# A change to a kernel

A Trainium2 kernel in raw Bass. Each change is traced through the code before it is run; then its result is given, and at the end why.

## The inputs

From the reference program:

~~~python
D_MODEL = 1024
BATCH = 1
SEQ = 512
DEPTH = 2
DEC_BATCH = 8
DEC_SEQ = 8
PAST_LEN = 256
PAGE_SIZE = 128
EPS = 1e-6
DN_HEADS = 4
DN_HEAD_DIM = 128
DN_WIDTH = DN_HEADS * DN_HEAD_DIM
CONV_WIDTH = 4
DN_CHUNK = 64
SWA_GROUPS = ((128, 1), (512, 4), (2048, 16))
N_SWA_GROUPS = len(SWA_GROUPS)
SWA_HEADS = 4
SWA_HEAD_DIM = 64
SWA_WIDTH = N_SWA_GROUPS * SWA_HEADS * SWA_HEAD_DIM
SWA_OUT = SWA_HEADS * SWA_HEAD_DIM
SWA_BLOCK = 128
ROPE_THETA = 10000.0
POOL_WINDOWS = (2, 4, 8, 16)
N_POOL_GROUPS = len(POOL_WINDOWS)
POOL_GROUP = 384
POOL_WIDTH = N_POOL_GROUPS * POOL_GROUP
POOL_BUF = max(POOL_WINDOWS) - 1
N_BRANCH = 3
IN_SIZES = (3 * DN_WIDTH, DN_WIDTH, DN_HEADS, DN_HEADS, 3 * SWA_WIDTH, POOL_WIDTH, N_BRANCH * D_MODEL)
IN_COLS = sum(IN_SIZES)
PEER_KEYS = 128
PEER_EXPERTS = PEER_KEYS * PEER_KEYS
PEER_HEADS = 8
PEER_TOPK = 16
PEER_DKEY = 256
PEER_BLOCK = 128
kernel_name = "hybrid_deltanet_dilated_pool_peer_step"
~~~

The reference program's inputs, by name, type and shape:

~~~text
x_prompt: float32 [1, 512, 1024]
x_sample: float32 [8, 8, 1024]
state_delta: float32 [2, 8, 4, 128, 128]
state_conv: float32 [2, 8, 3, 1536]
cache_win0: float32 [2, 8, 128, 2, 4, 64]
cache_win1: float32 [2, 8, 256, 2, 4, 64]
cache_win2: float32 [2, 8, 256, 2, 4, 64]
state_pool: float32 [2, 8, 15, 1536]
norm_mix: float32 [2, 1024]
w_in: float32 [2, 1024, 8968]
conv_w: float32 [2, 4, 1536]
a_log: float32 [2, 4]
dt_bias: float32 [2, 4]
dn_norm: float32 [2, 128]
w_pool: float32 [2, 4, 384, 384]
pool_scale: float32 [2, 1536]
w_branch: float32 [2, 2304, 1024]
w_out: float32 [2, 1024, 1024]
norm_ffn: float32 [2, 1024]
peer_query: float32 [2, 1024, 2048]
peer_subkeys: float32 [2, 2, 128, 128]
peer_up: float32 [2, 16384, 1024]
peer_down: float32 [2, 16384, 1024]
norm_final: float32 [1024]
~~~

## The kernel

This version passes the check below. Parts that the changes do not touch are left out, as marked.

~~~python
import itertools
import math
import numpy as np
from contextlib import ExitStack
import concourse.bass as bass
from concourse import mybir
F32 = mybir.dt.float32
U32 = mybir.dt.uint32
ALU = mybir.AluOpType
ACT = mybir.ActivationFunctionType
AX = mybir.AxisListType
D = 1024
DEPTH = 2
SEQ, NB, NT = 512, 8, 8
PAST = 256
# ... lines 16 to 19 left out
GROUPS = ((128, 1), (512, 4), (2048, 16))
SLOTS, SD = 4, 64
SW = len(GROUPS) * SLOTS * SD
POOLS = (2, 4, 8, 16)
PG = 384
PW = len(POOLS) * PG
PBUF = max(POOLS) - 1
C_Z, C_AB, C_B = QKV, QKV + 512, QKV + 512 + 2 * H
C_U = C_B + 3 * SW
C_G = C_U + PW
# ... lines 30 to 32 left out
NQ = PH * 2
P = 128
TILES = 5
KT = D // P
NS = NB * NT
TOK = SEQ + NS
HALF = TOK // 2
# ... lines 40 to 57 left out
def constants():
# ... lines 59 to 97 left out
    first = 32 * (token % 32 // NT) + token % NT
# ... lines 99 to 102 left out
class Semaphores:
    def __init__(self, make, keep, mixing, experts):
        self.loaded = make("loaded")
        self.loaded2 = make("loaded2")
# ... lines 107 to 111 left out
        self.stored = mixing("stored")
# ... lines 113 to 119 left out
        self.act_a = make("act_a")
# ... lines 121 to 124 left out
        self.dve_a = make("dve_a")
# ... lines 126 to 131 left out
        self.copied = make("copied")
        self.summed = make("summed")
        self.squared = make("squared")
        self.mean_in = make("mean_in")
        self.rooted = make("rooted")
        self.normed = make("normed")
# ... lines 138 to 143 stand in the diff
        self.next_gamma = experts("next_gamma")
        self.next_squared = experts("next_squared")
        self.next_mean = experts("next_mean")
# ... lines 147 to 211 left out
AT_MIX, AT_LATE, AT_WORK = 0, 8192, 16384
AT_OC = AT_WORK + 16384
class Room:
    def __init__(self, nc, at, end):
        self.nc, self.at, self.end = nc, at, end
# ... lines 217 to 223 left out
class Link:
    def __init__(self, eng, sem):
        self.eng, self.sem, self.n, self.base = eng, sem, 0, 0
    def __call__(self, ins):
        ins.then_inc(self.sem, 1)
        self.n += 1
        self.eng.wait_ge(self.sem, self.base + self.n)
# ... lines 231 to 235 left out
def table(g, name, rows=P):
    o, n = CONST[name]
    return g.consts[0:rows, o:o + n]
def ident(g, rows=P):
    return table(g, "ident", rows)[:, 0:rows]
def layer(ap, l):
    names = " ".join(f"d{i}" for i in range(len(ap.shape) - 1))
    first = names.split(" ")[0]
    return ap[bass.ds(l, 1)].rearrange(f"a {names} -> (a {first}) {names[len(first) + 1:]}")
# ... lines 245 to 247 left out
def clear_other_set(pool, g):
    for first, last in g.runs[1 - g.turn]:
        pool.sem_clear(range(first, last + 1))
def clear_single(pool, runs):
    for first, last in runs:
        pool.sem_clear(range(first, last + 1))
IDENT_AT = CONST["ident"][0]
def opening(nc, g, t, places):
    s = g.s
    sb = places.inner.above()
    rows = sb("rows", [P, TILES, D])
    gam, junk, ss = sb("gam", [P, D]), sb("junk", [P, D]), sb("ss", [P, 8])
    known = slice(IDENT_AT, IDENT_AT + P)
    rest = [slice(a, b) for a, b in ((0, IDENT_AT), (IDENT_AT + P, N_CONST)) if b > a]
    assert CONST["ident"][1] == P and len(rest) == 1
    with nc.Block() as block:
# ... lines 264 to 272 left out
        def _(pool):
            nc.gpsimd.memset(g.ones[:], 1.0).then_inc(s.filled, 1)
            nc.gpsimd.memset(g.before[:], 0.0).then_inc(s.filled, 1)
            pool.wait_ge(s.filled, 2)
        @block.scalar
        def _(act):
            act.dma_start(gam[:], t["norm_mix"][bass.ds(0, 1)].broadcast_to([P, D])).then_inc(s.loaded2, 16)
            act.dma_start(g.consts[:, known], t["consts"][:, known]).then_inc(s.loaded, 16)
            def turned(n):
                act.wait_ge(s.turned, n + 1)
                nc.scalar.copy(g.hT[:, 0:4, cols(n)], g.ps[:, 2 * (n % 2), :].rearrange("p (k c) -> p k c", k=4)[:, :, 0:ROWS[n]]
                               ).then_inc(s.act_a, 1)
# ... lines 285 to 332 left out
def project(nc, g, pe, u, weights, rhs, nk, done, free_a, free_b):
    if u >= BANKS_A:
        pe.wait_ge(free_a, u - BANKS_A + 1)
    if u >= BANKS_B:
        pe.wait_ge(free_b, 2 * (u - BANKS_B + 1))
    for k in range(nk):
        nc.tensor.matmul(part_a(g, u), weights(k), rhs(k)[:, 0:HALF], start=k == 0, stop=k == nk - 1)
        last = nc.tensor.matmul(part_b(g, u), weights(k), rhs(k)[:, HALF:TOK], start=k == 0, stop=k == nk - 1)
    last.then_inc(done, 1)
# ... lines 342 to 358 left out
def slab_ready(eng, g, i, ahead=0):
# ... lines 360 to 365 left out
EXT = CONV - 1 + SEQ + NB * (CONV - 1 + NT)
EXT_S = CONV - 1 + SEQ
class DeltaPlaces:
    def __init__(self, g, t, l):
        sb = g.space(AT_LATE)
        self.zT, self.cc = sb("zT", [P, 4, TOK]), sb("cc", [P, 12, TOK])
        self.vecs, self.ab = sb("vecs", [P, 64]), sb("ab", [P, TILES, 8])
        self.heads, self.gb = sb("heads", [P, 8]), sb("gb", [P, TILES, 8])
        self.inner, self.chunks = sb.above(), sb.above()
        self.ring = self.inner("ring", [P, 2, 4096])
        self.slabs = [layer(t["in_delta"], l)[i] for i in range(4)]
# ... lines 377 to 384 left out
def delta_in(nc, g, t, o, l, zT, cc, vecs, ab, heads, ring, slabs, sb):
    s = g.s
    ext, tail = sb("ext", [P, 12, EXT]), sb("tail", [P, 12, 27])
# ... lines 388 to 536 left out
BY_DVE = 4
def delta_chunks(nc, g, t, o, l, zT, cc, vecs, ab, heads, gb, sb, slab):
# ... lines 539 to 554 left out
    units = [unit for step in steps for unit in step]
# ... lines 556 to 566 left out
    def before(unit, among):
# ... lines 568 to 570 left out
    copied = lambda u: (s.rows_copied, u + 1) if u < BY_DVE else (s.act_e, u - BY_DVE + 1)
# ... lines 572 to 794 left out
    with nc.Block() as block:
# ... lines 796 to 929 left out
        def _(pool):
# ... lines 931 to 937 left out
            def decayed(h):
                k = 16 + h * NB
                nc.gpsimd.tensor_tensor(st[:, h], st[:, h], bc(lastg[:, k:k + NB], 2, HD), ALU.mult).then_inc(s.st_scaled, 1)
# ... lines 941 to 952 left out
        def _(act):
            link = Link(act, s.link_act)
            def turned_w(n):
                act.wait_ge(s.summed, n + 1)
                r = ROWS[n]
                nc.scalar.mul(wT[:, n * 512:n * 512 + H * r], g.ps[:, n % 2, 0:H * r], -1.0).then_inc(s.act_a, 1)
# ... lines 959 to 973 left out
            for half in range(2):
                nc.scalar.copy(carried_rows[:, half], g.ps[:, sample_bank[half], :]).then_inc(s.act_b, 1)
# ... lines 976 to 978 left out
            for half in range(2):
                nc.scalar.copy(query_rows[:, half], g.ps[:, sample_bank[half], :]).then_inc(s.act_b, 1)
            act.wait_ge(s.pe_b, 3)
            nc.scalar.copy(sample_new, bank(6, NS, HD)).then_inc(s.act_b, 1)
# ... lines 983 to 1071 left out
                                                   ).then_inc(s.out_done, 1)
    next_semaphores(g)
GATE_UNITS = 3 * KT
# ... lines 1075 to 1112 stand in the diff
            last = nc.tensor.matmul(g.ps[:, bank, 0:c.stop - c.start], self.ring[:, i % GATE_RING, k, :], hT[:, k, c],
                                    start=k == 0, stop=k == KT - 1)
        last.then_inc(s.gate_sum, 1)
    def copy(self, act, v, bank=7):
# ... lines 1117 to 1123 stand in the diff
AT_VALUES, AT_SLAB = AT_LATE + 1536, AT_LATE + 4608
AT_CACHES = AT_WORK + 10368
AT_PROMPT = AT_WORK + 22000
def window_slab(t, l, i):
    return layer(t["in_win"], l)[i]
def window_stage(nc, g, t, o, l, slots, slab):
    late, sb = g.space(AT_LATE), g.space(AT_WORK)
    vals_s, qkT_s = late("vals_s", [P, SW]), late("qkT_s", [P, 12, NS])
    vals = g.space(AT_VALUES)("vals", [P, 4, SW])
    gates = Gates(nc, g, t, RUN_OF[l], sb("gate_ring", [P, GATE_RING, KT, P]), sb("gate_out", [P, GATE_OUT, TOK]), l,
# ... lines 1134 to 1147 left out
def store_rows(eng, o, l, kv, rows, done):
    heads2 = lambda ap: ap.rearrange("b t v h d -> b t v (h d)")
    count = 0
    for i in range(3):
        for n in range(3 if i == 0 else 0, 4):
            at = n * P if i else 0
            eng.dma_start(heads2(layer(o[f"win{i}_p"], l))[0, at:at + P, kv], rows(n, i)).then_inc(done, 16)
            count += 16
        keep = min(GROUPS[i][0], PAST + NT)
        eng.dma_start(heads2(layer(o[f"win{i}_s"], l))[:, keep - NT:keep, kv], rows(4, i)).then_inc(done, 16)
        count += 16
    assert count == VALUE_STORES
def window_in(nc, g, t, o, l, slab, vals, vals_s, qkT, qkT_s, gates, sb):
# ... lines 1161 to 1169 left out
    with nc.Block() as block:
        @block.sync
        def _(sp):
# ... lines 1173 to 1176 left out
            sp.wait_ge(s.dve_a, 2 * TILES)
            store_rows(sp, o, l, 0, lambda n, i: qk[0:ROWS[n], n, SW + i * 256:SW + (i + 1) * 256], s.keys_stored)
        @block.gpsimd
        def _(pool):
            clear_other_set(pool, g)
            pool.wait_ge(s.delta_stored, DELTA_STORES * (l + 1))
            for n in range(TILES):
                r = ROWS[n]
                pool.wait_ge(s.act_b, 3 * TILES + n + 1)
                if n >= 2:
                    pool.wait_ge(s.dve_a, 2 * (n - 1))
# ... lines 1188 to 1194 left out
        def _(pe):
            for i in range(6):
# ... lines 1197 to 1201 left out
                for n in range(TILES):
# ... lines 1203 to 1214 left out
                    if i == 5:
                        pe.wait_ge(s.dve_a, 2 * n + 2)
# ... lines 1217 to 1229 left out
        def _(act):
            for i in range(6):
                for n in range(TILES):
# ... lines 1233 to 1235 left out
                    if n < 4:
                        nc.scalar.copy(dst, g.ps[0:r, u % 4, 0:WB]).then_inc(s.act_b, 1)
                    else:
                        nc.scalar.copy(dst[:, 0:WB // 2], g.ps[0:NS, u % 4, 0:WB // 2]).then_inc(s.link_act, 1)
                        nc.scalar.copy(dst[:, WB // 2:WB], g.ps[NS:P, u % 4, 0:WB // 2]).then_inc(s.act_b, 1)
# ... lines 1241 to 1248 left out
        def _(dve):
            link = Link(dve, s.link_dve)
            dve.wait_ge(s.delta_stored, DELTA_STORES * (l + 1))
            for n in range(TILES):
# ... lines 1253 to 1256 left out
                nc.vector.tensor_tensor(half(n, 0), work(n, 0), work(n, 2), ALU.subtract).then_inc(s.dve_a, 1)
                nc.vector.tensor_tensor(half(n, 1), work(n, 1), work(n, 3), ALU.add).then_inc(s.dve_a, 1)
SEG = (0, 256, 768, 1280)
LEN_S = (128, 256, 256)
def window_prompt(nc, g, o, l, vals, vals_s, qkT, gates, caches, sb):
# ... lines 1262 to 1264 left out
    units = [(n, h) for n in range(4) for h in range(SLOTS)]
# ... lines 1266 to 1283 left out
    def bank_free(pe, *event):
# ... lines 1285 to 1287 left out
        elif e >= 2:
            pe.wait_ge(s.dve_c, events[e - 2][1] + 1)
    mask = table(g, "amask")
    with nc.Block() as block:
# ... lines 1292 to 1295 left out
            caches.ahead(sp)
        @block.gpsimd
# ... lines 1298 to 1304 stand in the diff
        def _(pe):
            def scores(v):
                n, h0 = units[2 * v]
                if v:
                    pe.wait_ge(s.dve_a, 2 * v)
# ... lines 1310 to 1327 left out
            def weigh(u):
                if u == 0:
                    gates.project(pe, 0)
                pe.wait_ge(s.dve_b, u + 1)
                turn(u, 0)
# ... lines 1333 to 1342 stand in the diff
            def values(v):
                n, h0 = units[2 * v]
# ... lines 1345 to 1357 left out
        def _(act):
            quad = 0
            def exps(u):
# ... lines 1361 to 1363 left out
                nc.scalar.activation(sc[:, u % 2, 0:w], sc[:, u % 2, 0:w], ACT.Exp, bias=stat[:, u % 2, 1:2], scale=SD ** -0.5,
                                     accum_out=stat[:, u % 2, 2:3]).then_inc(s.act_a, 1)
            exps(0)
            for u in range(len(units)):
                n, h = units[u]
                if u == 0:
                    gates.copy(act, 0)
# ... lines 1371 to 1373 left out
                for q in range(3):
                    m = min(4, count - 4 * q)
                    if m > 0:
                        act.wait_ge(s.pe_b, quad + 1)
                        nc.scalar.copy(pT[:, u % 2, 4 * q:4 * q + m, :], g.ps[:, shared_bank("quad", u, q), 0:m * P].rearrange("p (k c) -> p k c", k=m)
                                       ).then_inc(s.act_b, 1)
# ... lines 1380 to 1390 stand in the diff
            def first(u):
                n, h = units[u]
# ... lines 1393 to 1401 left out
                last.then_inc(s.dve_a, 1)
                dve.wait_ge(s.dve_a, u + 1)
# ... lines 1404 to 1410 left out
            for u in range(len(units)):
                w = segments(units[u][0])[1]
                dve.wait_ge(s.act_a, u + 1)
# ... lines 1414 to 1427 left out
class Caches:
    def __init__(self, g, t, l, sb):
        self.g, self.t, self.l = g, t, l
        self.keys, self.values = [sb("kc", [P, QUAD, 10, P]), None], sb("vc", [P, QUAD, 5, 256])
# ... lines 1432 to 1438 left out
    def ahead(self, sp):
        self.load_keys(sp, 0, self.g.s.loaded2)
        self.load_values(sp, 0, self.g.s.loaded2)
        sp.wait_ge(self.g.s.loaded2, 96)
def window_samples(nc, g, t, l, vals_s, qkT_s, gates, caches, turned, low, high, slots):
    s = g.s
    caches.keys[1] = turned("kc", [P, QUAD, 10, P])
    apart = low("apart", [P, 6, NB, QUAD, NT])
    pT = high("pT", [P, 2, 8, P])
# ... lines 1448 to 1454 stand in the diff
    with nc.Block() as block:
# ... lines 1456 to 1462 stand in the diff
            caches.load_keys(sp, 1, s.map0)
            sp.dma_start(pool_slab(slots, 0), pool_weights(t, l, 0)).then_inc(s.pool_slab, 16)
            sp.wait_ge(s.pe_e, 2)
            caches.load_values(sp, 1, s.loaded2)
        @block.tensor
        def _(pe):
            def gate(i):
                if i < gates_left:
                    gates.project(pe, first_gate + i, gate_bank(i), 1 if i else 0)
            def scores(u):
                half, pair = S_UNITS[u]
                bank = score_bank(u)
                if u == 0:
                    pe.wait_ge(s.copied, 2)
# ... lines 1477 to 1503 left out
            def values(u):
# ... lines 1505 to 1509 left out
                if u == 2:
                    pe.wait_ge(s.loaded2, 16 * 5)
# ... lines 1512 to 1552 left out
        def _(act):
            def gate(i):
# ... lines 1555 to 1560 left out
            def turned(u):
# ... lines 1562 to 1564 left out
                nc.scalar.copy(pT[:, u % 2, 0:4], g.ps[:, score_bank(u), :].rearrange("p (k c) -> p k c", k=4)).then_inc(s.act_c, 1)
            def copy_sums(u):
# ... lines 1567 to 1569 left out
                nc.scalar.copy(sums[:, u % 2, :], g.ps[:, score_bank(u), 0:P]).then_inc(s.act_d, 1)
# ... lines 1571 to 1593 left out
        def _(dve):
            link = Link(dve, s.link_dve)
            def first(u):
# ... lines 1597 to 1620 left out
            def out(u):
# ... lines 1622 to 1624 left out
                for a in range(2):
                    rows = slice(a * SD, (a + 1) * SD)
# ... lines 1627 to 1635 left out
            for a in range(2):
                rows = slice(a * SD, (a + 1) * SD)
                nc.vector.tensor_copy(apart[rows, :, :, a], qkT_s[rows, 0:6, :].rearrange("p c (b t) -> p c b t", b=NB)).then_inc(s.copied, 1)
# ... lines 1639 to 1654 left out
UP = PBUF + SEQ
US = PBUF + NT
UW = UP + NB * US
KEPT = PBUF + NB * PBUF
POOL_UNITS = PW // P
POOL_ORDER = list(reversed(range(POOL_UNITS)))
# ... lines 1661 to 1669 stand in the diff
    wp, ext = sb("wp", [P, 2, 3, PG]), sb("ext", [P, 2, 3, UW])
    sums, spare = sb("sums", [P, 2, UW]), sb("spare", [P, 2, UW])
    diff = sb("diff", [P, 2, 3, TOK])
    tail = sb("tail", [P, len(POOLS), 3, KEPT])
    old = high("old", [P, POOL_UNITS, NB * PBUF])
    smp = lambda i, c: ext[:, i, c, UP:UW].rearrange("p (b j) -> p b j", b=NB)
    G = len(POOLS)
    maps_in = (s.map0, s.map1)
# ... lines 1678 to 1684 stand in the diff
        def _(sp):
            sp.dma_start(old[:], layer(t["pool"], l)).then_inc(s.loaded, 16)
            sp.dma_start(pool_slab(slots, 1), pool_weights(t, l, 1)).then_inc(s.slab0, 16)
            for k in range(2):
                sp.dma_start(wp[:, k], layer(t["w_pool"], l)[group(k)]).then_inc(maps_in[k], 16)
            sp.wait_ge(s.slab_free, 1)
            sp.dma_start(pool_slab(slots, 2), pool_weights(t, l, 2)).then_inc(s.slab1, 16)
            sp.wait_ge(s.pe_d, 6)
            sp.dma_start(wp[:, 0], layer(t["w_pool"], l)[group(2)]).then_inc(maps_in[0], 16)
            sp.wait_ge(s.slab_free, 2)
            gates.stored_all(sp)
            merge.load(sp, 0)
            sp.wait_ge(s.pe_d, 12)
            sp.dma_start(wp[:, 1], layer(t["w_pool"], l)[group(3)]).then_inc(maps_in[1], 16)
# ... lines 1699 to 1701 left out
            for k in range(G):
                sp.wait_ge(s.pool_a, 2 * k + 2)
                sp.dma_start(layer(o["pool"], l)[group(k)], tail[:, k]).then_inc(s.pool_stored, 16)
            sp.wait_ge(s.pool_stored, 16 * G * (l + 1))
        @block.gpsimd
        def _(pool):
# ... lines 1708 to 1710 left out
            for i in range(2):
                nc.gpsimd.memset(ext[:, i, :, 0:PBUF], 0.0).then_inc(s.filled, 1)
            pool.wait_ge(s.filled, 2)
            for k in range(G):
                i = k % 2
                pool.wait_ge(s.dve_a, 6 * k + 6)
                pool.wait_ge(s.dve_b, k + 1)
                nc.gpsimd.tensor_copy(tail[:, k, :, 0:PBUF], ext[:, i, :, UP - PBUF:UP]).then_inc(s.pool_a, 1)
                nc.gpsimd.tensor_copy(tail[:, k, :, PBUF:].rearrange("p c (b j) -> p c b j", b=NB),
                                      ext[:, i, :, UP:UW].rearrange("p c (b j) -> p c b j", b=NB)[:, :, :, NT:]).then_inc(s.pool_a, 1)
        @block.tensor
        def _(pe):
            def maps(k):
                pe.wait_ge(maps_in[k % 2], 16 * (k // 2 + 1))
                pe.wait_ge(s.dve_c, 3 * k + 3)
                for c in range(3):
                    for a in range(2):
# ... lines 1728 to 1730 left out
                        for i in range(3):
                            last = nc.tensor.matmul(map_bank(m), wp[:, k % 2, i, c * P:(c + 1) * P],
                                                    diff[:, k % 2, i, a * HALF:(a + 1) * HALF], start=i == 0, stop=i == 2)
                        last.then_inc(s.pe_d, 1)
            def raw(p):
                u = POOL_ORDER[p]
                w = pool_slab(slots, p // 4)
                if p == 0:
                    pe.wait_ge(s.pool_slab, 16 * (l + 1))
# ... lines 1740 to 1751 stand in the diff
                    pe.sem_inc(s.slab_free, 1)
            for k in range(G):
                raw(3 * k)
# ... lines 1755 to 1760 left out
        def _(act):
            def raw(p):
                k, c = p // 3, unit(p)[1]
# ... lines 1764 to 1769 stand in the diff
                for c in range(3):
                    u = 3 * group(k) + c
                    for a in range(2):
                        m = 6 * k + 2 * c + a
                        act.wait_ge(s.pe_d, m + 1)
                        nc.scalar.mul(oc[:, u, a * HALF:(a + 1) * HALF], map_bank(m), g.pscale[:, u:u + 1]).then_inc(s.act_d, 1)
# ... lines 1776 to 1784 left out
        def _(dve):
            link = Link(dve, s.link_dve)
            o_c, _ = CONST["count"]
            def old_rows(k):
                gi = group(k)
# ... lines 1790 to 1792 left out
                    dve.wait_ge(s.pool_a, 2 * (k - 1))
                nc.vector.tensor_copy(ext[:, k % 2, :, UP:UW].rearrange("p c (b j) -> p c b j", b=NB)[:, :, :, 0:PBUF],
                                      old[:, 3 * gi:3 * gi + 3].rearrange("p c (b j) -> p c b j", b=NB)).then_inc(s.dve_b, 1)
# ... lines 1796 to 1808 stand in the diff
                link(nc.vector.tensor_tensor(src[:, 1:UW], e[:, 1:UW], e[:, 0:UW - 1], ALU.add))
                while span < w:
                    link(nc.vector.tensor_tensor(other[:, 2 * span - 1:UW], src[:, 2 * span - 1:UW], src[:, span - 1:UW - span], ALU.add))
# ... lines 1812 to 1814 left out
                link(nc.vector.scalar_tensor_tensor(out=d[:, 0:SEQ], in0=src[:, PBUF:UP], scalar=1.0 / w, in1=e[:, PBUF:UP],
                                                    op0=ALU.mult, op1=ALU.subtract))
                nc.vector.scalar_tensor_tensor(out=d[:, SEQ:TOK].rearrange("p (b j) -> p b j", b=NB),
                                               in0=src[:, UP:UW].rearrange("p (b j) -> p b j", b=NB)[:, :, PBUF:], scalar=1.0 / w,
                                               in1=smp(k % 2, c)[:, :, PBUF:], op0=ALU.mult, op1=ALU.subtract).then_inc(s.link_dve, 1)
# ... lines 1820 to 1822 left out
                nc.vector.tensor_tensor(d[:, 0:16], d[:, 0:16], e[:, PBUF:PBUF + 16], ALU.subtract).then_inc(s.dve_c, 1)
# ... lines 1824 to 1834 left out
class Merge:
    def __init__(self, g, t, l, slots):
        self.g, self.l, self.slots = g, l, slots
        self.w_b, self.logits = layer(t["w_branch"], l), layer(t["gate_rows"], l)
    def slot(self, j):
        return self.slots[j % MERGE_RING]
    def weights(self, j):
        return self.slot(j)[:, 0:18 * P].rearrange("p (k c) -> p k c", k=18)
    def gate(self, j):
        return self.slot(j)[:, 18 * P:18 * P + 3 * TOK].rearrange("p (b c) -> p b c", b=3)
    def load(self, sp, j):
        sem = self.g.s.merge_in[j % MERGE_RING]
        sp.dma_start(self.weights(j), self.w_b[j]).then_inc(sem, 16)
        sp.dma_start(self.gate(j), self.logits[3 * j:3 * j + 3].rearrange("b p c -> p b c")).then_inc(sem, 16)
    def loaded(self, eng, j):
        uses = len(range(j % MERGE_RING, KT, MERGE_RING))
        eng.wait_ge(self.g.s.merge_in[j % MERGE_RING], 32 * (self.l * uses + j // MERGE_RING + 1))
class Output:
    ORDER = (4, 0, 1, 2, 3)
    def __init__(self, nc, g, t, l, oc, merge, rows, late):
        self.nc, self.g, self.l, self.merge, self.rows, self.late = nc, g, l, merge, rows, late
        self.src = (g.oa, g.ob, oc)
        self.w_o, self.gamma = rows_of(layer(t["w_out"], l)), t["norm_ffn"][bass.ds(l, 1)]
        sb = g.space(AT_WORK)
        self.merged, self.w_out, self.term = sb("merged", [P, KT, TOK]), sb("w_out", [P, KT, D]), sb("term", [P, TOK])
        mix = g.space(AT_MIX)
        self.gam, self.junk, self.ss = mix("gam", [P, D]), mix("junk", [P, D]), mix("ss", [P, 8])
        self.columns = [(j, b) for j in range(KT) for b in range(3)]
        self.units = len(self.columns)
# ... lines 1864 to 1869 left out
    def sync(self, sp):
# ... lines 1871 to 1878 left out
        sp.dma_start(self.gam[:], self.gamma.broadcast_to([P, D])).then_inc(s.loaded2, 16)
# ... lines 1880 to 1926 left out
    def turned(self, eng, copy, n, half):
        g, s, v = self.g, self.g.s, self.place(n)
        eng.wait_ge(s.turned, v + 1)
        copy(self.late.hT[:, 4 * half:4 * half + 4, cols(n)],
             g.ps[:, 2 * (v % 2) + half, :].rearrange("p (k c) -> p k c", k=4)[:, :, 0:ROWS[n]]).then_inc((s.hT_a, s.hT_b)[half], 1)
    def scalar(self, act, first_queries, first_scores):
        nc, g, s = self.nc, self.g, self.g.s
        for j in range(KT):
            self.merge.loaded(act, j)
            nc.scalar.activation(self.merge.gate(j), self.merge.gate(j), ACT.Sigmoid).then_inc(s.gate_open, 1)
# ... lines 1937 to 1950 left out
    def vector(self, dve, link, first_route):
# ... lines 1952 to 1964 left out
        for v, n in enumerate(self.ORDER):
# ... lines 1966 to 1979 left out
            if v == 0:
                dve.wait_ge(s.loaded2, 16)
# ... lines 1982 to 1984 left out
class Late:
    def __init__(self, room):
        self.places = room[:, 0:LATE * 2 * D].rearrange("p (i d) -> p i d", i=LATE)
        parts, at = [], 0
        for shape in ((KT, TOK), (3, KT, P), (2, P)):
            n = math.prod(shape)
            names = "abc"[:len(shape)]
            sizes = dict(zip(names, shape))
            parts.append(room[:, at:at + n].rearrange(f"p ({' '.join(names)}) -> p {' '.join(names)}", **sizes))
            at += n
        self.hT, self.ring, self.keysT = parts
class Router:
    def __init__(self, nc, g, sb, sc, sc0, ids, gates):
        self.nc, self.g, self.sc, self.sc0, self.ids, self.gates = nc, g, sc, sc0, ids, gates
        self.top, self.at = sb("top", [P, 2, TOPK]), sb("at", [P, 2, TOPK], U32)
        self.atf, self.best = sb("atf", [P, 2, TOPK]), sb("best", [P, TOPK])
        self.pos, self.two = sb("pos", [P, TOPK], U32), sb("two", [P, 2, TOPK], U32)
        self.twof, self.num, self.den = sb("twof", [P, 2, TOPK]), sb("num", [P, 2, TOPK]), sb("den", [P, 2, 2])
        self.cand, self.pick = sb("cand", [P, TOPK * TOPK]), sb("pick", [P, 2, TOPK, TOPK])
# ... lines 2004 to 2012 left out
    def part(self, dve, link, n, h, k):
# ... lines 2014 to 2029 left out
        else:
# ... lines 2031 to 2040 left out
            v.tensor_scalar(self.ids[self.chosen(n, h)], self.num[0:r, 0], g.before[0:r], None, ALU.add).then_inc(g.s.routed, 1)
# ... lines 2042 to 2056 left out
CHOICES = PH * TOPK
COUNT = [CHOICES * ROWS[n] // P for n in range(TILES)]
PAIRS = sum(COUNT)
# ... lines 2060 to 2065 left out
EARLY, MIXED, LATE = 8, 2, 2
LATE_WORDS = 4 * 2 * D
# ... lines 2068 to 2071 left out
NEAR = 2 * P
# ... lines 2073 to 2090 left out
BATCHES = ((0, 1, 2), ROUTES_DONE + 3), ((3,), TILE_END[TILES - 2] + 5)
GATES_AT = BATCHES[0][1] + 15
# ... lines 2093 to 2100 left out
def rows_at(i):
    return [n for tiles, start in BATCHES for n in tiles if i == start + len(tiles) + 4 + 2 * (n - tiles[0])]
# ... lines 2103 to 2111 stand in the diff
FIRST_SUM = min(q for q in BY_TENSOR if TILE_OF[q] == LAST_TILE - 1)
FIRST_OWN = min(q for q in BY_VECTOR if TILE_OF[q] == LAST_TILE)
added_by = lambda q: len([k for k in BY_VECTOR if k <= q])
class NextNorm:
    def __init__(self, nc, g, t, l, o, rows, hT, places):
        self.nc, self.g, self.t, self.l, self.o, self.rows, self.hT, self.places = nc, g, t, l, o, rows, hT, places
        self.gamma = t["norm_mix"][bass.ds(l + 1, 1)] if hT is not None else t["norm_final"]
        sb = g.space(AT_MIX + KT * TOK)
        self.gam, self.junk, self.ss, self.spare = sb("gam", [P, D]), sb("junk", [P, D]), sb("ss", [P, 8]), sb("spare", [P, 8])
        if hT is not None:
            late = g.space(AT_LATE + LATE * 2 * D)
            self.ahead = Gates(nc, g, t, RUN_AHEAD, late("gate_ring", [P, GATE_RING, KT, P]), late("gate_out", [P, GATE_OUT, AHEAD]), 0,
                               g.s.ahead_weights, g.s.ahead_stored)
    def sync(self, sp):
        s, g = self.g.s, self.g
        if self.hT is not None:
            sp.wait_ge(s.pe_b, NQ)
            sp.wait_ge(s.far_sums, NQ)
            for i in range(GATE_RING):
                self.ahead.load(sp, i)
        sp.dma_start(self.gam[:], self.gamma.broadcast_to([P, D])).then_inc(s.next_gamma, 16)
        if self.hT is None:
            for n in range(LAST_TILE):
                sp.wait_ge(s.next_rows, n + 1)
                sp.dma_start(self.o["y_p"][0, n * P:(n + 1) * P], self.rows[:, n]).then_inc(s.y_stored, 16)
            for a in range(2):
                sp.wait_ge(s.next_rows, LAST_TILE + a + 1)
                sp.dma_start(self.o["y_s"].rearrange("b t d -> (b t) d")[:, a * 512:(a + 1) * 512],
# ... lines 2140 to 2146 stand in the diff
                sp.wait_ge(s.added, len(BY_VECTOR))
                sp.wait_ge(s.downs_done, SUMMED[PAIRS - 5 + 2 * i])
                to, src = self.places.first_slab(i)
# ... lines 2150 to 2173 left out
    def scale(self, n, columns):
        r = ROWS[n]
        self.nc.vector.scalar_tensor_tensor(out=self.rows[0:r, n, columns], in0=self.g.x[0:r, n, columns], scalar=self.ss[0:r, n:n + 1],
                                            in1=self.gam[0:r, columns], op0=ALU.mult, op1=ALU.mult).then_inc(self.g.s.next_rows, 1)
# ... lines 2178 to 2267 left out
def score_expert_stage(nc, g, t, l, rows, sc, sc0, ids, gates, router, late, w_q, out, sb, following):
# ... lines 2269 to 2282 left out
    slots = {}
# ... lines 2284 to 2288 left out
    halves = [(u + v, a) for u in range(0, NQ, 2) for a in range(2) for v in range(2)]
    columns = lambda u, a: slice(NEAR, TOK) if a else slice(P if u < 2 else 0, NEAR)
# ... lines 2291 to 2303 left out
    with nc.Block() as block:
# ... lines 2305 to 2460 left out
        def _(pe):
# ... lines 2462 to 2515 left out
            for i, (n, c0) in enumerate(BY_GROUP):
# ... lines 2517 to 2543 left out
                if i == TILE_END[LAST_TILE]:
                    pe.wait_ge(s.added, len(BY_VECTOR))
# ... lines 2546 to 2551 left out
def build(nc, t, o):
    with ExitStack() as ctx:
        g = State()
        sb = lambda name, shape, dt=F32: ctx.enter_context(nc.sbuf_tensor(fresh(name), shape, dt))
# ... lines 2556 to 2564 left out
        def runs_of(numbers):
            numbers, runs = sorted(numbers), []
            first = numbers[0]
            for a, b in zip(numbers, numbers[1:] + [None]):
                if b != a + 1:
                    runs.append((first, a))
                    first = b
            return runs
        (keep, _), (mixing, of_mixing), (experts, of_experts) = common(), common(), common()
        def one_set(suffix):
            numbers = []
            def make(name):
                sem = ctx.enter_context(nc.semaphore(name + suffix))
# ... lines 2578 to 2587 left out
        g.before = sb("before", [P, 1])
# ... lines 2589 to 2591 left out
        g.ps = ctx.enter_context(nc.psum_tensor("ps", [P, 8, 512], F32))
        columns = [g.space(AT_MIX)("hT", [P, KT, TOK]) for l in range(DEPTH)] + [None]
        places = [DeltaPlaces(g, t, l) for l in range(DEPTH)] + [None]
        g.hT = columns[0]
        opening(nc, g, t, places[0])
        for l in range(DEPTH):
# ... lines 2598 to 2601 left out
            slots = [g.space(AT_LATE + i * SLOT)("slot", [P, SLOT]) for i in range(2)]
            gates = window_stage(nc, g, t, o, l, slots, slab)
# ... lines 2604 to 2607 left out
            rows, ids, gates = ffn("rows", [P, TILES, D]), ffn("ids", [P, TILES, CHOICES], U32), ffn("gates", [P, TILES, CHOICES])
            sc, sc0 = g.space(AT_MIX)("sc", [P, NQ, TILES - 1, KEYS]), ffn("sc", [P, 2, 2, KEYS])
            router = Router(nc, g, ffn, sc, sc0, ids, gates)
            late = Late(g.space(AT_LATE)("late", [P, LATE_WORDS]))
# ... lines 2612 to 2621 left out
def win(i, prompt):
    rows = min(GROUPS[i][0], SEQ if prompt else PAST + NT)
    return (DEPTH, 1 if prompt else NB, rows, 2, SLOTS, SD)
OUTPUTS = [("y_p", (1, SEQ, D)), ("y_s", (NB, NT, D)), ("delta_p", (DEPTH, 1, H, HD, HD)), ("delta_s", (DEPTH, NB, H, HD, HD)),
           ("conv", (DEPTH, P, 12, 27)),
           ("win0_p", win(0, True)), ("win0_s", win(0, False)), ("win1_p", win(1, True)), ("win1_s", win(1, False)),
           ("win2_p", win(2, True)), ("win2_s", win(2, False)), ("pool", (DEPTH, len(POOLS), P, 3, KEPT))]
def columns_first(a):
    return a.reshape(a.shape[:-1] + (a.shape[-1] // P, P))
def blocks_first(w, width):
    shape = w.shape[:-2] + (w.shape[-2] // P, P, w.shape[-1] // width, width)
    lead = tuple(range(len(shape) - 4))
    n = len(lead)
    return w.reshape(shape).transpose(lead + (n + 2, n + 1, n, n + 3))
def turned_weights(inputs):
    w_in = inputs["w_in"]
    delta, pool, gate = w_in[:, :, 0:C_AB], w_in[:, :, C_U:C_G], w_in[:, :, C_G:]
# ... lines 2639 to 2645 stand in the diff
    conv = columns_first(inputs["state_conv"]).transpose(0, 4, 3, 1, 2)
    pool = columns_first(inputs["state_pool"]).transpose(0, 4, 3, 1, 2)
    vecs = [columns_first(inputs["conv_w"]).transpose(0, 3, 1, 2).reshape(DEPTH, P, 48),
            columns_first(inputs["pool_scale"]).transpose(0, 2, 1), inputs["dn_norm"].reshape(DEPTH, P, 1)]
    keys = np.concatenate([inputs[f"cache_win{i}"][:, :, :, 0] for i in range(3)], axis=2)
    keys = keys.reshape(DEPTH, NB, 5, P, 2, P).transpose(0, 1, 5, 2, 4, 3)
    return {"conv": conv.reshape(DEPTH, P, 12, 24), "pool": pool.reshape(DEPTH, P, POOL_UNITS, NB * PBUF),
            "vecs": np.concatenate(vecs, axis=2), "keys_t": keys.reshape(DEPTH, NB, P, 10, P),
# ... lines 2654 to 2662 left out
def kernel(**inputs):
    _names.clear()
    import concourse.bacc as bacc
    from concourse.bass_utils import run_bass_kernel_spmd as run
    nc = bacc.Bacc("TRN2", target_bir_lowering=False, num_devices=1)
    arrays = {f"in_{name}": np.ascontiguousarray(inputs[name]) for name in INPUTS if name not in TURNED}
    for name, a in itertools.chain(turned_inputs(inputs).items(), turned_weights(inputs).items()):
        arrays[f"in_{name}"] = np.ascontiguousarray(a)
    arrays["in_norm_final"] = arrays["in_norm_final"].reshape(1, D)
# ... lines 2672 to 2677 stand in the diff
    r = run(nc, [arrays], core_ids=[0])
    return returned(r.results[0])
~~~

## The check

Each version is built for the chip and then run in the instruction-level simulator with its race detector on. The run must end, and the outputs must be finite and agree with the reference within bounds. A version can fail by a data race, a semaphore race, a deadlock, NaN or inf, wrong values, a read of memory that it has not written, or a refusal by the build. The simulator fills memory that was never written with NaN and refuses most reads of bytes that still belong to an earlier tile.

## Change 1, to the kernel above

~~~diff
--- before.py
+++ after.py
@@ -138,6 +138,7 @@
         self.turned = make("turned")
         self.out_done = make("out_done")
         self.ahead_weights = [self.dve_a, self.dve_b, self.dve_c]
+        self.rows_in = [self.loaded2, self.copied]
         self.ahead_stored = [self.dve_d, self.dve_e]
         self.dots_done = experts("dots_done")
         self.added = experts("added")
@@ -1075,38 +1076,49 @@
 GATE_RING = 3
 GATE_OUT = 2
 class GateRun:
-    def __init__(self, layer_of, halves, before):
-        self.layer, self.halves, self.before = layer_of, halves, before
+    def __init__(self, layer_of, halves, before, units):
+        self.layer, self.halves, self.before, self.units = layer_of, halves, before, units
         self.per = len(halves)
-        self.total = self.per * GATE_UNITS
+        self.total = self.per * units
+    def under_prompt(self, u):
+        if self.per == 2:
+            return [2 * u, 2 * u + 1]
+        return [u + u // 2, u + u // 2 + 1][0:1 + u % 2]
+    def done_under_prompt(self):
+        return 1 + max(self.under_prompt(4 * SLOTS - 1))
 AHEAD = 3 * P
-GATE_RUNS = (GateRun(0, (slice(0, HALF), slice(HALF, TOK)), 0), GateRun(1, (slice(0, AHEAD),), 2 * GATE_UNITS),
-             GateRun(1, (slice(AHEAD, TOK),), 3 * GATE_UNITS))
+AHEAD_UNITS = GATE_UNITS + PW // P
+GATE_RUNS = (GateRun(0, (slice(0, HALF), slice(HALF, TOK)), 0, GATE_UNITS), GateRun(1, (slice(0, AHEAD),), 2 * GATE_UNITS, AHEAD_UNITS),
+             GateRun(1, (slice(AHEAD, TOK),), 2 * GATE_UNITS + AHEAD_UNITS, GATE_UNITS))
 RUN_AHEAD = 1
 RUN_OF = (0, 2)
 class Gates:
     def __init__(self, nc, g, t, run, ring, out, l, weights_in, stored):
         self.nc, self.g, self.number, self.run = nc, g, l, GATE_RUNS[run]
-        self.w, self.rows = layer(t["in_gate"], self.run.layer), layer(t["gate_rows"], self.run.layer)
+        self.w = [layer(t["in_gate"], self.run.layer)[i] for i in range(GATE_UNITS)]
+        self.columns = slice(self.run.halves[0].start, self.run.halves[-1].stop)
+        self.rows = [layer(t["gate_rows"], self.run.layer)[i][:, self.columns] for i in range(GATE_UNITS)]
+        if run == RUN_AHEAD:
+            self.w += [layer(t["in_pool"], self.run.layer)[u] for u in range(PW // P)]
+            self.rows += [t["pool_rows"][u] for u in range(PW // P)]
         self.ring, self.out, self.weights_in, self.stored = ring, out, weights_in, stored
-        self.columns = slice(self.run.halves[0].start, self.run.halves[-1].stop)
     def stored_all(self, eng):
         for i in range(GATE_OUT):
-            eng.wait_ge(self.stored[i], 16 * (self.number + 1) * (GATE_UNITS // GATE_OUT))
+            eng.wait_ge(self.stored[i], 16 * (self.number + 1) * (self.run.units // GATE_OUT))
     def load(self, eng, i):
         eng.dma_start(self.ring[:, i % GATE_RING], self.w[i]).then_inc(self.weights_in[i % GATE_RING], 16)
     def store(self, eng, i):
         eng.wait_ge(self.g.s.gate_copied, self.run.before + self.run.per * (i + 1))
         width = self.columns.stop - self.columns.start
-        eng.dma_start(self.rows[i][:, self.columns], self.out[:, i % GATE_OUT, 0:width]).then_inc(self.stored[i % GATE_OUT], 16)
-        if i + GATE_RING < GATE_UNITS:
+        eng.dma_start(self.rows[i], self.out[:, i % GATE_OUT, 0:width]).then_inc(self.stored[i % GATE_OUT], 16)
+        if i + GATE_RING < self.run.units:
             self.load(eng, i + GATE_RING)
     def project(self, pe, v, bank=7, behind=0, hT=None):
         nc, g, s = self.nc, self.g, self.g.s
         hT = g.hT if hT is None else hT
         i, c = v // self.run.per, self.run.halves[v % self.run.per]
         if v % self.run.per == 0:
-            pe.wait_ge(self.weights_in[i % GATE_RING], 16 * (self.number * (GATE_UNITS // GATE_RING) + i // GATE_RING + 1))
+            pe.wait_ge(self.weights_in[i % GATE_RING], 16 * (self.number * (self.run.units // GATE_RING) + i // GATE_RING + 1))
         if self.run.before + v - behind > 0:
             pe.wait_ge(s.gate_copied, self.run.before + v - behind)
         for k in range(KT):
@@ -1117,7 +1129,7 @@
         g, s = self.g, self.g.s
         i, c = v // self.run.per, self.run.halves[v % self.run.per]
         if v % self.run.per == 0 and (self.number or i >= GATE_OUT):
-            act.wait_ge(self.stored[i % GATE_OUT], 16 * (self.number * (GATE_UNITS // GATE_OUT) + i // GATE_OUT))
+            act.wait_ge(self.stored[i % GATE_OUT], 16 * (self.number * (self.run.units // GATE_OUT) + i // GATE_OUT))
         act.wait_ge(s.gate_sum, self.run.before + v + 1)
         at = c.start - self.columns.start
         self.nc.scalar.copy(self.out[:, i % GATE_OUT, at:at + c.stop - c.start], g.ps[:, bank, 0:c.stop - c.start]).then_inc(s.gate_copied, 1)
@@ -1298,7 +1310,7 @@
         def _(pool):
             clear_other_set(pool, g)
             clear_single(pool, g.mixing_runs)
-            for i in range(len(units) - 1):
+            for i in range(gates.run.done_under_prompt() // gates.run.per - 1):
                 gates.store(pool, i)
             pool.wait_ge(s.values_stored, (l + 1) * VALUE_STORES)
         @block.tensor
@@ -1333,10 +1345,10 @@
                 if u % 2 == 0 and u + 2 < len(units):
                     scores(u // 2 + 1)
                 if u:
-                    gates.project(pe, gates.run.per * u)
+                    gates.project(pe, gates.run.under_prompt(u)[0])
                 turn(u, 1)
-                if gates.run.per == 2:
-                    gates.project(pe, 2 * u + 1)
+                for v in gates.run.under_prompt(u)[1:]:
+                    gates.project(pe, v)
                 turn(u, 2)
                 if u % 2:
                     values(u // 2)
@@ -1380,11 +1392,12 @@
                         quad += 1
                     if q == 0:
                         if u:
-                            gates.copy(act, gates.run.per * u)
+                            gates.copy(act, gates.run.under_prompt(u)[0])
                         if u + 1 < len(units):
                             exps(u + 1)
-                    elif q == 1 and gates.run.per == 2:
-                        gates.copy(act, 2 * u + 1)
+                    elif q == 1:
+                        for v in gates.run.under_prompt(u)[1:]:
+                            gates.copy(act, v)
         @block.vector
         def _(dve):
             link = Link(dve, s.link_dve)
@@ -1448,7 +1461,7 @@
     sc, stat = [low("sc", [P, S_WIDTH]), high("sc", [P, S_WIDTH])], low("stat", [P, 2, 4])
     sums = low("sums", [P, 2, P])
     mask = table(g, "smask")
-    first_gate = gates.run.per * 4 * SLOTS
+    first_gate = gates.run.done_under_prompt()
     gates_left = gates.run.total - first_gate
     gate_bank = lambda i: 0 if i % 2 else 7
     score_bank = lambda u: 3 + 2 * (u % 2)
@@ -1456,7 +1469,7 @@
         @block.gpsimd
         def _(pool):
             clear_other_set(pool, g)
-            for i in range(4 * SLOTS - 1, GATE_UNITS - 1):
+            for i in range(first_gate // gates.run.per - 1, GATE_UNITS - 1):
                 gates.store(pool, i)
         @block.sync
         def _(sp):
@@ -1661,9 +1674,10 @@
 POOL_SLABS = POOL_UNITS // 4
 SLOT = 4096
 def pool_weights(t, l, i):
-    return layer(t["in_pool"], l)[POOL_SLABS - 1 - i]
+    first = 4 * (POOL_SLABS - 1 - i)
+    return layer(t["in_pool"], l)[first:first + 4].rearrange("u p k c -> p u k c")
 def pool_slab(slots, i):
-    return slots[(i + 1) % 2][:].rearrange("p (k c) -> p k c", k=KT)
+    return slots[(i + 1) % 2][:].rearrange("p (u k c) -> p u k c", u=4, k=KT)
 def pool_stage(nc, g, t, o, l, oc, slots, merge, gates):
     s = g.s
     sb, high = g.space(AT_WORK), g.space(AT_OC + PW // P * TOK)
@@ -1678,7 +1692,8 @@
     group = lambda k: G - 1 - k
     unit = lambda p: divmod(POOL_ORDER[p], 3)
     bank_a = lambda p: g.ps[:, p % 2, 0:HALF]
-    bank_b = lambda p: g.ps[:, 2 + p % 2, 0:HALF]
+    known = AHEAD if l else HALF
+    bank_b = lambda p: g.ps[:, 2 + p % 2, 0:TOK - known]
     map_bank = lambda m: g.ps[:, 4 + m % 3, 0:HALF]
     with nc.Block() as block:
         @block.sync
@@ -1740,12 +1755,14 @@
                 elif p % 4 == 0:
                     pe.wait_ge((s.slab1, s.slab0)[p // 4 % 2], 16)
                 if p >= 2:
-                    pe.wait_ge(s.act_a, p - 1)
+                    if l == 0:
+                        pe.wait_ge(s.act_a, p - 1)
                     pe.wait_ge(s.dve_a, 2 * (p - 1))
                 for k in range(KT):
-                    weights = w[:, k, (u % 4) * P:(u % 4 + 1) * P]
-                    nc.tensor.matmul(bank_a(p), weights, g.hT[:, k, 0:HALF], start=k == 0, stop=k == KT - 1)
-                    last = nc.tensor.matmul(bank_b(p), weights, g.hT[:, k, HALF:TOK], start=k == 0, stop=k == KT - 1)
+                    weights = w[:, u % 4, k, :]
+                    if l == 0:
+                        nc.tensor.matmul(bank_a(p), weights, g.hT[:, k, 0:HALF], start=k == 0, stop=k == KT - 1)
+                    last = nc.tensor.matmul(bank_b(p), weights, g.hT[:, k, known:TOK], start=k == 0, stop=k == KT - 1)
                 last.then_inc(s.pe_a, 1)
                 if p % 4 == 3:
                     pe.wait_ge(s.pe_a, p + 1)
@@ -1764,6 +1781,11 @@
                 if k >= 2:
                     act.wait_ge(s.dve_c, 3 * (k - 1))
                     act.wait_ge(s.pool_a, 2 * (k - 1))
+                if l:
+                    if p % 3 == 0:
+                        rows = t["pool_rows"][3 * group(k):3 * group(k) + 3].rearrange("u p c -> p u c")
+                        act.dma_start(ext[:, k % 2, :, PBUF:PBUF + AHEAD], rows).then_inc(s.rows_in[k % 2], 16)
+                    return
                 act.wait_ge(s.pe_a, p + 1)
                 nc.scalar.copy(ext[:, k % 2, c, PBUF:PBUF + HALF], bank_a(p)).then_inc(s.act_a, 1)
             def scale(k):
@@ -1796,13 +1818,16 @@
             def raw(p):
                 k, c = p // 3, unit(p)[1]
                 dve.wait_ge(s.pe_a, p + 1)
-                nc.vector.tensor_copy(ext[:, k % 2, c, PBUF + HALF:UP], bank_b(p)[:, 0:SEQ - HALF]).then_inc(s.dve_a, 1)
-                nc.vector.tensor_copy(smp(k % 2, c)[:, :, PBUF:], bank_b(p)[:, SEQ - HALF:HALF].rearrange("p (b j) -> p b j", b=NB)
+                nc.vector.tensor_copy(ext[:, k % 2, c, PBUF + known:UP], bank_b(p)[:, 0:SEQ - known]).then_inc(s.dve_a, 1)
+                nc.vector.tensor_copy(smp(k % 2, c)[:, :, PBUF:], bank_b(p)[:, SEQ - known:TOK - known].rearrange("p (b j) -> p b j", b=NB)
                                       ).then_inc(s.dve_a, 1)
             def means(p):
                 k, (gi, c) = p // 3, unit(p)
                 w, e, d = POOLS[gi], ext[:, k % 2, c], diff[:, k % 2, c]
-                dve.wait_ge(s.act_a, p + 1)
+                if l:
+                    dve.wait_ge(s.rows_in[k % 2], 16 * (k // 2 + 1))
+                else:
+                    dve.wait_ge(s.act_a, p + 1)
                 dve.wait_ge(s.dve_a, 2 * p + 2)
                 dve.wait_ge(s.dve_b, k + 1)
                 src, other, span = sums[:, p % 2], spare[:, p % 2], 2
@@ -2103,9 +2128,8 @@
 def turns_at(i):
     return rows_at(i - 2)
 def gates_at(i):
-    v, late = divmod(i - GATES_AT, 2)
-    return [v] if 0 <= v < GATE_RUNS[RUN_AHEAD].total and not late else []
-BY_VECTOR = [q for q in range(2 * GATES_AT, PAIRS - 6) if q % 6 == 5]
+    return [v for v in range(GATE_RUNS[RUN_AHEAD].total) if GATES_AT + 4 * v // 3 == i]
+BY_VECTOR = [q for q in range(2 * GATES_AT, PAIRS - 6) if q % 2 == 1]
 BY_TENSOR = [q for q in range(PAIRS) if q not in BY_VECTOR]
 SUMMED = list(itertools.accumulate(0 if q in BY_VECTOR else 1 for q in range(PAIRS)))
 TILE_OF = [n for n, c0 in BY_GROUP for k in range(GROUP)]
@@ -2140,7 +2164,7 @@
                              self.rows[0:NS, LAST_TILE, a * 512:(a + 1) * 512]).then_inc(s.y_stored, 16)
             sp.wait_ge(s.y_stored, 16 * (LAST_TILE + 2))
         else:
-            for i in range(GATE_UNITS):
+            for i in range(AHEAD_UNITS):
                 self.ahead.store(sp, i)
             self.ahead.stored_all(sp)
             for i in range(2):
@@ -2639,7 +2663,7 @@
     ab = np.concatenate([w_in[:, :, C_AB:C_B], np.zeros((DEPTH, D, 24), np.float32)], axis=2)
     gate = blocks_first(gate, P).reshape(DEPTH, 3, KT, P, KT, P).transpose(0, 2, 1, 3, 4, 5)
     return {"in_delta": blocks_first(delta, 512), "in_ab": blocks_first(ab, 32)[:, 0], "in_win": blocks_first(w_in[:, :, C_B:C_U], WB),
-            "in_pool": blocks_first(pool, 512), "in_gate": gate.reshape(DEPTH, GATE_UNITS, P, KT, P),
+            "in_pool": blocks_first(pool, P), "in_gate": gate.reshape(DEPTH, GATE_UNITS, P, KT, P),
             "w_pool": blocks_first(inputs["w_pool"], PG)[:, :, 0], "w_branch": blocks_first(inputs["w_branch"], P),
             "peer_query": blocks_first(inputs["peer_query"], P)}
 def turned_inputs(inputs):
@@ -2672,6 +2696,7 @@
     arrays["in_peer"] = np.concatenate([arrays.pop(f"in_{name}") for name in TABLES], axis=2)
     arrays["in_consts"] = constants()
     t = {name[3:]: nc.dram_tensor(name, a.shape, mybir.dt.from_np(a.dtype), kind="ExternalInput").ap() for name, a in arrays.items()}
+    t["pool_rows"] = nc.dram_tensor("pool_rows", (PW // P, P, AHEAD), F32, kind="Internal").ap()
     t["gate_rows"] = nc.dram_tensor("gate_rows", (DEPTH, GATE_UNITS, P, TOK), F32, kind="Internal").ap()
     o = {name: nc.dram_tensor(f"out_{name}", shape, F32, kind="ExternalOutput").ap() for name, shape in OUTPUTS}
     build(nc, t, o)
~~~

### Trace

1. Hunks in order.
   - `rows_in` aliases `loaded2` and `copied`.
   - `GateRun` gains `units`, `under_prompt` and `done_under_prompt`. Run 1 grows to 36 units and run 2's `before` moves.
   - `Gates` builds lists `w` and `rows`. Run 1 appends `in_pool` weights and `pool_rows` destinations. The counts use `run.units`.
   - `window_prompt` and `window_samples` change store ranges, projects and copies (bank 7, `gate_copied`, `gate_sum`).
   - The pool slabs take shape `[P, 4, KT, P]`.
   - `pool_stage` in layer 1 computes only columns 384 to 575 (banks 2, 3). ACT DMAs the rest from `pool_rows` into `ext`, and DVE waits on `rows_in`.
   - `gates_at` and `BY_VECTOR` are denser, and `NextNorm.sync` stores 36 units.
   - `in_pool` host layout changes, and a DRAM tensor `pool_rows` is added.

2. Run counters. Run 0 makes 2·24 = 48 copies. Run 1 has `before` 48 and total 1·36. Run 2 has `before` 2·24 + 36 = 84. The first project of run 2 waits `gate_copied` 84, which is what runs 0 and 1 leave. For run 1, `number` is 0. Ring uses are 36/3 = 12 per semaphore and output uses 36/2 = 18, so `stored_all` waits 16·1·18 = 288 on `dve_d` and on `dve_e`. Units 0, 2, ..., 34 make 18 increments of 16. Runs 0 and 2 keep 24 units, so their layer-1 offsets 16·8 and 16·12 are unchanged. The counters agree.

3. Units under the prompt, run 2 (`per` 1): u=0 gives [0], u=1 [1, 2], u=2 [3], u=3 [4, 5], u=8 [12], u=15 [22, 23]. `done_under_prompt()` is 24 with no gap or repeat. For run 0 it is [2u, 2u+1], and the end is 32. At u=0, unit 0 goes through the `u == 0` lines and `[1:]` is empty for run 2. PE order at u=1 is project 1, `turn(u, 1)`, project 2, `turn(u, 2)`. ACT order is copy 1 at q=0 and copy 2 at q=1. That is the order layer 0 uses with two halves, on the same bank 7. Could project 2 overwrite bank 7 early? It waits `gate_copied` 84 + 2, the increment of copy 1. The bank closes.

4. Stores of run 2. The prompt loop is `range(24 // 1 - 1)`, units 0 to 22, and loads units 3 to 23. Unit 22 projects after its weights arrive. That load follows store 19, which needs copy 19 only, so no cycle forms. Copy 23 waits `stored[1]` at 16·(12 + 11), satisfied by store 21, which Pool issues in the same loop. In `window_samples` the range is `range(23, 23)`, empty; layer 0's is `range(15, 23)` as before. Is unit 23 lost? The old loop also ended at 22, and `stored_all` in the pool stage counted 12 per buffer, so the store of 23 stands in an unprinted line. `first_gate` is 24 and `gates_left` 0. PE's `if i < gates_left` skips everything. ACT's matching body is left out and is not judged.

5. Weights layout. `blocks_first(pool, P)` turns (2, 1024, 1536) into (2, 12, 128, 8, 128). `layer(...)[u]` is [128, 8, 128], equal to a ring slot `[P, KT, P]`. `pool_weights` for i=0 takes units 8 to 11, for i=2 units 0 to 3. The view has 4·8·128 = 4096 words, equal to `SLOT`. At p=0, u=11 and `u % 4` = 3, so the weight is unit 11; at p=4, u=7 is index 3 of units 4 to 7; at p=11, u=0 is index 0. Correct.

6. Who writes `pool_rows` before it is read? Run 1 appends `in_pool` of layer 1 as units 24 to 35, and `store` sends [P, 384] to `pool_rows[u]`. `range(AHEAD_UNITS)` covers all 36 and `stored_all` waits 288 on both buffers, which includes every store. The Trainium skill says only the full increment means all data landed; per output buffer, each later copy waits the previous store, so counts do not blur. Layer 1's pool stage comes later. DRAM order closes.

7. `ext` in layer 1. For k=0 the DMA writes columns 15 to 398 of all three c from `pool_rows[9:12]`. DVE's `raw` writes 399 to 526 (128 columns, bank columns 0 to 127) and samples from bank columns 128 to 191. `TOK - known` is 192, so each column has one writer, and Pool's memset covers only 0 to 14. For k=2, ACT waits `dve_c` 3 and `pool_a` 2 before the DMA, so means and tail of group 0 have finished with the slot. For k=3 the values are 6 and 4.

8. Can the `rows_in` increments blur? Group 0 and group 2 share `loaded2`. The second DMA is issued after `dve_c` 3, which DVE reaches only past its wait for 16. The later wait is 32. `copied` does the same for groups 1 and 3. The printed pool-stage lines do not otherwise use either, and `clear_other_set` alternates the sets. `window_samples` waiting `loaded2` 80 after the prompt waited 96 shows that stages start from zero. Left-out lines could use either; no printed one does.

9. Removed waits. PE drops `act_a` only when `bank_a` is not written. It still waits `dve_a` 2·(p−1), and the two DVE reads of bank 2 + p%2 are counted there. DVE swaps `act_a` for `rows_in`. Pool's tail reads columns 512 to 526 and samples, both written by DVE and covered by `dve_a` 6k + 6. ACT may issue DMAs, since it is an HWDGE engine in the Trainium skill.

10. Expert schedule. 4·v//3 gives 0, 1, 2, 4, 5, 6, ..., and 46 at v=35: one unit at most per i, ending where the old spacing (2·23 = 46) ended. PAIRS is 4·128 + 64 = 576, so `BY_VECTOR` ends at 569 and `SUMMED[571]`, `SUMMED[573]` still name tensor pairs. Tile starts are even, so each tile's first pair stays with PE. An odd tile end such as 511 can now belong to DVE; 511 % 6 is 1, so formerly it did not. Do PE's `stop` and the evacuation assume the last pair is PE's? Those lines are left out. `added_by`, `SUMMED` and `FIRST_SUM` are computed from the lists, which fits a general treatment, but this step does not close fully. The same holds for ACT's copy position relative to PE's project on consecutive i.

11. Weighing. No printed line shows a fault. The riskiest new access is ACT's DMA into `ext` at k=2, closed by `act.wait_ge(s.dve_c, 3 * (k - 1))` and `act.wait_ge(s.pool_a, 2 * (k - 1))`. The remaining doubt lies in unprinted expert lines, where a hang or a race could come from the denser gates and vector sums. The forecast is a pass.

Verdict before the run: it passes the check (chance of passing: 74 in 100).

### Result

The version passed the check. It also gave the right result on a Trainium2 chip.

## Why change 1 passed

A near version failed with a semaphore race:

~~~text
SemaphoreRace: DVE (I-24126) waits for semaphore $223 loaded2_1 >= 16, which can be met by Activation (I-24052) (incremented it to 16) and also by Activation (I-24053) (incremented it to 32): on hardware the wait may pass after either.
~~~

From that version to this one:

~~~diff
--- before.py
+++ after.py
@@ -139,4 +139,5 @@
         self.out_done = make("out_done")
         self.ahead_weights = [self.dve_a, self.dve_b, self.dve_c]
+        self.rows_in = [self.loaded2, self.copied]
         self.ahead_stored = [self.dve_d, self.dve_e]
         self.dots_done = experts("dots_done")
@@ -1784,5 +1785,5 @@
                     if p % 3 == 0:
                         rows = t["pool_rows"][3 * group(k):3 * group(k) + 3].rearrange("u p c -> p u c")
-                        act.dma_start(ext[:, k % 2, :, PBUF:PBUF + AHEAD], rows).then_inc(s.loaded2, 16)
+                        act.dma_start(ext[:, k % 2, :, PBUF:PBUF + AHEAD], rows).then_inc(s.rows_in[k % 2], 16)
                     return
                 act.wait_ge(s.pe_a, p + 1)
@@ -1825,5 +1826,5 @@
                 w, e, d = POOLS[gi], ext[:, k % 2, c], diff[:, k % 2, c]
                 if l:
-                    dve.wait_ge(s.loaded2, 16 * (k + 1))
+                    dve.wait_ge(s.rows_in[k % 2], 16 * (k // 2 + 1))
                 else:
                     dve.wait_ge(s.act_a, p + 1)
~~~

The easiest place to break was the completion count of ACT's loads from `pool_rows` into `ext`. Groups 0 and 1 use different slots, and the waits `if k >= 2:` do not hold either back, so both DMAs can be in flight together.

In the near version both added 16 to `loaded2`, and `means` waited `16 * (k + 1)`. The message shows it: the wait `loaded2_1 >= 16` on DVE could be met by Activation's increment to 16 (I-24052) or by the next one to 32 (I-24053). The two are likely the loads of groups 0 and 1. The Trainium skill's DMA page gives the rule: with two DMAs in flight on one semaphore, the later one's engine completions can fill the earlier one's count, so each slot in flight needs its own semaphore.

Here `.then_inc(s.rows_in[k % 2], 16)` and `dve.wait_ge(s.rows_in[k % 2], 16 * (k // 2 + 1))` give each slot one. Group 2 reuses `loaded2` only after `act.wait_ge(s.dve_c, 3 * (k - 1))`, and DVE reaches 3 only past its wait for 16; group 3 does the same on `copied` at 6. So no two loads in flight share a count.

The trace in hindsight. The forecast was right. Step 8 decided it: it asked whether the `rows_in` increments blur and closed groups 0 and 2 by `dve_c` 3. It argued reuse of one semaphore and did not say outright that groups 0 and 1 overlap, which is what the near version got wrong.

Recounted: 48 copies before run 1, 84 before run 2, 288 per output buffer, 46 as the last `4 * v // 3`, 576 pairs, 192 bank columns; all hold.

Step 4 inferred the store of unit 23, and step 10 left the tile-end sums and ACT's copy order open, because those lines are left out. Step 8 also rested partly on unprinted uses of `loaded2` and `copied`. The pass settles these for the checker, and the chip run gave the right result.

To carry over. When a change adds DMAs that fill alternate slots, check whether two can be in flight on one semaphore; if so, and a wait counts only the earlier one, each slot needs its own, and a later load on the same semaphore must be ordered after that wait or after the earlier load's completion.
